# Cross-attention V projected directly in token-major layout, part of the input-weight split moved to accumulating DMAs, background-work quota adjusted

A Trainium2 kernel in Tile, reviewed for correctness before it was run.

## The reference

~~~python
import math
import jax, jax.numpy as jnp
from jax import lax
import numpy as np
D_MODEL = 1024
BATCH = 1
SEQ = 1024
DEPTH = 1
N_MEM = 256
MIX_WIDTH = D_MODEL
DA_WIDTH = MIX_WIDTH // 2
CV_WIDTH = MIX_WIDTH - DA_WIDTH
DA_HEADS = 4
DA_VDIM = DA_WIDTH // DA_HEADS
DA_QKDIM = DA_VDIM // 2
ROT_DIM = DA_QKDIM // 4
ROPE_THETA = 500000.0
Q_BLOCK = 128
CV_KERNEL = 31
X_HEADS = 4
X_HEAD_DIM = D_MODEL // X_HEADS
D_FF = 2816
FFN_KERNEL = 3
EPS = 1e-6
Q_COLS = DA_HEADS * 2 * DA_QKDIM
K_COLS = DA_HEADS * 2 * DA_QKDIM
V_COLS = DA_HEADS * DA_VDIM
CV_COLS = 2 * CV_WIDTH
IN_COLS = Q_COLS + K_COLS + V_COLS + CV_COLS
kernel_name = "hybrid_diffattn_conformer_convffn_block"
def rmsnorm(x, g):
    xf = x.astype(jnp.float32)
    y = xf * lax.rsqrt(jnp.mean(xf * xf, axis=-1, keepdims=True) + EPS)
    return (y * g.astype(jnp.float32)).astype(x.dtype)
def layernorm(x, g, b):
    xf = x.astype(jnp.float32)
    mu = jnp.mean(xf, axis=-1, keepdims=True)
    var = jnp.mean(jnp.square(xf - mu), axis=-1, keepdims=True)
    y = (xf - mu) * lax.rsqrt(var + EPS)
    return (y * g.astype(jnp.float32) + b.astype(jnp.float32)).astype(x.dtype)
def causal_dwconv(x, w):
    k, c = w.shape
    return lax.conv_general_dilated(
        x, w[:, None, :].astype(x.dtype), window_strides=(1,),
        padding=[(k - 1, 0)], dimension_numbers=("NWC", "WIO", "NWC"),
        feature_group_count=c)
def partial_rope(t, positions):
    half = ROT_DIM // 2
    inv_freq = ROPE_THETA ** (-jnp.arange(0, ROT_DIM, 2, dtype=jnp.float32) / ROT_DIM)
    ang = positions.astype(jnp.float32)[..., None] * inv_freq
    cos = jnp.cos(ang)[:, :, None, None, :]
    sin = jnp.sin(ang)[:, :, None, None, :]
    tf = t.astype(jnp.float32)
    t1, t2, rest = tf[..., :half], tf[..., half:ROT_DIM], tf[..., ROT_DIM:]
    out = jnp.concatenate([t1 * cos - t2 * sin, t2 * cos + t1 * sin, rest], axis=-1)
    return out.astype(t.dtype)
def diff_attention(q, k, v, lam):
    b, h, _, s, d = q.shape
    dv = v.shape[-1]
    nblk = s // Q_BLOCK
    scale = 1.0 / math.sqrt(d)
    qb = q.reshape(b, h, 2, nblk, Q_BLOCK, d).transpose(3, 0, 1, 2, 4, 5)
    kpos = jnp.arange(s)
    def one_block(args):
        q_blk, i = args
        sc = jnp.einsum("bhcqd,bhckd->bhcqk", q_blk, k).astype(jnp.float32) * scale
        qpos = i * Q_BLOCK + jnp.arange(Q_BLOCK)
        mask = kpos[None, :] <= qpos[:, None]
        sc = jnp.where(mask, sc, -jnp.inf)
        p = jax.nn.softmax(sc, axis=-1)
        a = p[:, :, 0] - lam * p[:, :, 1]
        return jnp.einsum("bhqk,bhkv->bhqv", a.astype(v.dtype), v)
    out = lax.map(one_block, (qb, jnp.arange(nblk)))
    return out.transpose(1, 0, 3, 2, 4).reshape(b, s, h, dv)
def hybrid_mixer(h, positions, layer_idx, w_in, lam_q1, lam_k1, lam_q2, lam_k2,
                 subln_g, cv_dw_w, cv_dw_b, cv_ln_g, cv_ln_b, w_out):
    b, s, _ = h.shape
    proj = jnp.einsum("bsd,dc->bsc", h, w_in)
    o1 = Q_COLS
    o2 = o1 + K_COLS
    o3 = o2 + V_COLS
    q = proj[..., :o1].reshape(b, s, DA_HEADS, 2, DA_QKDIM)
    k = proj[..., o1:o2].reshape(b, s, DA_HEADS, 2, DA_QKDIM)
    v = proj[..., o2:o3].reshape(b, s, DA_HEADS, DA_VDIM)
    u = proj[..., o3:]
    q = partial_rope(q, positions).transpose(0, 2, 3, 1, 4)
    k = partial_rope(k, positions).transpose(0, 2, 3, 1, 4)
    v = v.transpose(0, 2, 1, 3)
    lam_init = 0.8 - 0.6 * math.exp(-0.3 * layer_idx)
    lam = (jnp.exp(jnp.sum(lam_q1.astype(jnp.float32) * lam_k1.astype(jnp.float32)))
           - jnp.exp(jnp.sum(lam_q2.astype(jnp.float32) * lam_k2.astype(jnp.float32)))
           + lam_init)
    a = diff_attention(q, k, v, lam)
    a = rmsnorm(a, subln_g) * (1.0 - lam_init)
    a = a.reshape(b, s, DA_WIDTH)
    c = u[..., :CV_WIDTH] * jax.nn.sigmoid(u[..., CV_WIDTH:])
    c = causal_dwconv(c, cv_dw_w) + cv_dw_b.astype(c.dtype)
    c = jax.nn.silu(layernorm(c, cv_ln_g, cv_ln_b))
    y = jnp.concatenate([a, c], axis=-1)
    return jnp.einsum("bsc,cd->bsd", y, w_out)
def cross_attention(h, m, w_cq, w_ckv, w_co):
    b, s, _ = h.shape
    q = jnp.einsum("bsd,de->bse", h, w_cq).reshape(b, s, X_HEADS, X_HEAD_DIM)
    kv = jnp.einsum("bmd,de->bme", m, w_ckv)
    k = kv[..., :D_MODEL].reshape(b, m.shape[1], X_HEADS, X_HEAD_DIM)
    v = kv[..., D_MODEL:].reshape(b, m.shape[1], X_HEADS, X_HEAD_DIM)
    sc = jnp.einsum("bshd,bmhd->bhsm", q, k).astype(jnp.float32) / math.sqrt(X_HEAD_DIM)
    p = jax.nn.softmax(sc, axis=-1).astype(v.dtype)
    o = jnp.einsum("bhsm,bmhd->bshd", p, v).reshape(b, s, D_MODEL)
    return jnp.einsum("bse,ed->bsd", o, w_co)
def conv_ffn(h, w_up, ffn_dw_w, w_down):
    up = jnp.einsum("bsd,df->bsf", h, w_up)
    up = causal_dwconv(up, ffn_dw_w)
    z = jax.nn.silu(up[..., :D_FF]) * up[..., D_FF:]
    return jnp.einsum("bsf,fd->bsd", z, w_down)
def setup_inputs(seed: int = 0) -> dict:
    key = jax.random.key(seed)
    ks = jax.random.split(key, 24)
    f32 = jnp.float32
    def nrm(k, shape, scale):
        return jax.random.normal(k, shape, f32) * scale
    def gain(k, shape):
        return 1.0 + 0.02 * jax.random.normal(k, shape, f32)
    L = DEPTH
    return {
        "x": jax.random.normal(ks[0], (BATCH, SEQ, D_MODEL), f32),
        "mem": jax.random.normal(ks[1], (BATCH, N_MEM, D_MODEL), f32),
        "positions": jnp.broadcast_to(jnp.arange(SEQ, dtype=jnp.int32), (BATCH, SEQ)),
        "norm_mix_g": gain(ks[2], (L, D_MODEL)),
        "w_in": nrm(ks[3], (L, D_MODEL, IN_COLS), D_MODEL ** -0.5),
        "lam_q1": nrm(ks[4], (L, DA_QKDIM), 0.1),
        "lam_k1": nrm(ks[5], (L, DA_QKDIM), 0.1),
        "lam_q2": nrm(ks[6], (L, DA_QKDIM), 0.1),
        "lam_k2": nrm(ks[7], (L, DA_QKDIM), 0.1),
        "subln_g": gain(ks[8], (L, DA_VDIM)),
        "cv_dw_w": nrm(ks[9], (L, CV_KERNEL, CV_WIDTH), CV_KERNEL ** -0.5),
        "cv_dw_b": nrm(ks[10], (L, CV_WIDTH), 0.02),
        "cv_ln_g": gain(ks[11], (L, CV_WIDTH)),
        "cv_ln_b": nrm(ks[12], (L, CV_WIDTH), 0.02),
        "w_out": nrm(ks[13], (L, MIX_WIDTH, D_MODEL), MIX_WIDTH ** -0.5),
        "norm_cross_g": gain(ks[14], (L, D_MODEL)),
        "norm_mem_g": gain(ks[15], (L, D_MODEL)),
        "w_cq": nrm(ks[16], (L, D_MODEL, D_MODEL), D_MODEL ** -0.5),
        "w_ckv": nrm(ks[17], (L, D_MODEL, 2 * D_MODEL), D_MODEL ** -0.5),
        "w_co": nrm(ks[18], (L, D_MODEL, D_MODEL), D_MODEL ** -0.5),
        "norm_ffn_g": gain(ks[19], (L, D_MODEL)),
        "w_up": nrm(ks[20], (L, D_MODEL, 2 * D_FF), D_MODEL ** -0.5),
        "ffn_dw_w": nrm(ks[21], (L, FFN_KERNEL, 2 * D_FF), FFN_KERNEL ** -0.5),
        "w_down": nrm(ks[22], (L, D_FF, D_MODEL), D_FF ** -0.5),
        "norm_final_g": gain(ks[23], (D_MODEL,)),
    }
def reference(x, mem, positions, norm_mix_g, w_in, lam_q1, lam_k1, lam_q2, lam_k2,
              subln_g, cv_dw_w, cv_dw_b, cv_ln_g, cv_ln_b, w_out,
              norm_cross_g, norm_mem_g, w_cq, w_ckv, w_co,
              norm_ffn_g, w_up, ffn_dw_w, w_down, norm_final_g):
    h = x
    for l in range(DEPTH):
        h = h + hybrid_mixer(rmsnorm(h, norm_mix_g[l]), positions, l, w_in[l],
                             lam_q1[l], lam_k1[l], lam_q2[l], lam_k2[l], subln_g[l],
                             cv_dw_w[l], cv_dw_b[l], cv_ln_g[l], cv_ln_b[l], w_out[l])
        h = h + cross_attention(rmsnorm(h, norm_cross_g[l]), rmsnorm(mem, norm_mem_g[l]),
                                w_cq[l], w_ckv[l], w_co[l])
        h = h + conv_ffn(rmsnorm(h, norm_ffn_g[l]), w_up[l], ffn_dw_w[l], w_down[l])
    return rmsnorm(h, norm_final_g)
_drawn_inputs = setup_inputs
def setup_inputs(seed=0):
    import zlib
    import numpy as np
    out = dict(_drawn_inputs(seed))
    spreads = {}
    factors = {'lam_k1': 3.477,
     'lam_q2': 3.695,
     'subln_g': 5.307,
     'cv_dw_b': 3.702,
     'cv_ln_g': 6.04,
     'cv_ln_b': 7.25,
     'norm_cross_g': 8.0,
     'norm_mem_g': 8.0,
     'norm_ffn_g': 4.362,
     'norm_final_g': 2.909}
    for name, (base, spread) in spreads.items():
        noise = np.random.default_rng([zlib.crc32(name.encode()), seed]).standard_normal(out[name].shape)
        drawn = base * np.exp(spread * noise) if base else spread * noise
        out[name] = __import__('jax').numpy.asarray(drawn.astype(out[name].dtype))
    for name, factor in factors.items():
        out[name] = (out[name] * factor).astype(out[name].dtype)
    return out
~~~

## The kernel before

This version passed the check below.

Parts that the change does not touch are left out, as marked.

~~~python
import math
from contextlib import ExitStack
import concourse.bass as bass
import concourse.tile as tile
from concourse import mybir
from concourse.masks import make_identity
from concourse._compat import with_exitstack
F32 = mybir.dt.float32
F32R = mybir.dt.float32r
BF16 = mybir.dt.bfloat16
I32 = mybir.dt.int32
AF = mybir.ActivationFunctionType
ALU = mybir.AluOpType
AX = mybir.AxisListType
PSUM = bass.MemoryType.PSUM
DRAM = bass.MemoryType.DRAM
P = 128
S = 1024
D = 1024
KT = D // P
NB = S // P
HALF = 512
N_MEM = 256
NH = 4
DV = 128
QK = 64
CV_K = 31
XH = 4
XD = 256
FT = 22
EPS = 1e-6
LAM_INIT = 0.8 - 0.6 * math.exp(-0.3 * 0)
NEG = -1.0e30
MAGIC = 1.5 * 2.0 ** 23
_COLS = {}
# ... lines 36 to 40 left out
NVEC = _n
# ... lines 42 to 47 left out
def hybrid_block_kernel(ctx: ExitStack, tc: tile.TileContext, xT, memT, pos, vecs, lams, ropec,
                        wi, wv, wo, wq, wkv, wc, wu, wd, gfin, outT, outB):
    nc = tc.nc
    cp = ctx.enter_context(tc.tile_pool(name="cp", bufs=1))
    sm_ = ctx.enter_context(tc.tile_pool(name="sm", bufs=2))
    pq = ctx.enter_context(tc.tile_pool(name="pq", bufs=8))
    pt = ctx.enter_context(tc.tile_pool(name="pt", bufs=26))
    pw = [ctx.enter_context(tc.tile_pool(name="pw", bufs=2))]
    big_scope = ExitStack()
    big = [big_scope.enter_context(tc.tile_pool(name="big", bufs=2, space=PSUM))]
    bank_scope = ExitStack()
    mbank_scope = ExitStack()
    mbank = mbank_scope.enter_context(tc.tile_pool(name="mbank", bufs=1, space=PSUM))
    bank = [bank_scope.enter_context(tc.tile_pool(name="bank", bufs=3, space=PSUM))]
    dr = ctx.enter_context(tc.tile_pool(name="dr", bufs=1, space=DRAM))
# ... lines 63 to 66 left out
    def R():
        return pt.tile([P, S], F32R, tag="t", name=nm("r"))
    def Q(dt=F32):
        return pq.tile([P, S], dt, tag="q", name=nm("q"))
    def T(dt=F32):
        return pt.tile([P, S], dt, tag="t", name=nm("t"))
    def BIG():
        return big[0].tile([P, S], F32, tag="big", name=nm("big"))
    def BK():
        return bank[0].tile([P, HALF], F32, tag="bk", name=nm("bk"))
    def MB():
        return mbank.tile([P, HALF], F32, tag="mb", name=nm("mb"))
    def small(w, tag="s", bufs=4):
        return sm_.tile([P, w], F32, tag=f"{tag}{w}", name=nm("s"), bufs=bufs)
    def halfT(dt=F32):
        return sm_.tile([P, HALF], dt, tag="half", name=nm("half"), bufs=5)
    def ACC():
        return sm_.tile([P, S], F32, tag="acc", name=nm("acc"), bufs=1)
    def f(ap):
        return ap.bitcast(F32)
    ident = cp.tile([P, P], F32, name="ident")
    make_identity(nc, ident)
    identb = cp.tile([P, P], BF16, name="identb")
    nc.vector.tensor_copy(out=identb, in_=ident)
    maskb = cp.tile([P, P], BF16, name="maskb")
    nc.gpsimd.memset(maskb, 0.0)
    nc.gpsimd.affine_select(out=maskb, in_=maskb, pattern=[[-1, P]], compare_op=ALU.is_ge,
                            fill=NEG, base=0, channel_multiplier=1)
    ones = cp.tile([P, 1], F32, name="ones")
    nc.vector.memset(ones, 1.0)
    mhalf = cp.tile([P, 8], F32, name="mhalf")
    nc.vector.memset(mhalf, -0.5)
    vec = cp.tile([P, NVEC], F32, name="vec")
    warm = cp.tile([P, HALF], BF16, name="warm")
    nc.vector.memset(warm, 1.0)
    act0 = cp.tile([P, 1], F32, name="act0")
    nc.scalar.activation(act0, ones, AF.Square)
    wps = BK()
    for _ in range(9):
        nc.tensor.matmul(wps, warm[:, :P], warm, start=True, stop=True)
    def vcol(name, i=0):
        o, w = _COLS[name]
        return vec[:, o + i:o + i + 1]
    def w4(w, i):
        return w[i].rearrange("p k m -> p (k m)")
    seq = []
    in_order = [12, 8, 0, 1, 13, 9, 2, 3, 14, 10, 4, 5, 6, 7, 15, 11]
    for m in in_order:
        seq.append(("in", m, w4(wi, m), "r"))
    for i in range(4):
        seq.append(("v", i, w4(wv, i), "r"))
    for m in range(16):
        seq.append(("kv", m, w4(wkv, m), "r"))
    for m in range(8):
        seq.append(("out", m, w4(wo, m), "r"))
    for m in range(8):
        seq.append(("cq", m, w4(wq, m), "r"))
    for m in range(8):
        seq.append(("co", m, w4(wc, m), "r"))
    FIN = list(range(FT - 4, FT))
    n_front = len(seq)
    for p_ in range(FT):
        seq.append(("dn", p_, wd[p_], "rd"))
    index = {(a, b): i for i, (a, b, _, _) in enumerate(seq)}
    prepped = {}
    wpos = [0]
    wend = [n_front]
    loaded = []
    def load_w():
        kind, m, src, mode = seq[wpos[0]]
        wpos[0] += 1
        raw = pw[0].tile([P, S], F32, tag="raw", name=nm("raw"), bufs=3)
        nc.sync.dma_start(out=raw, in_=src)
        loaded.append((kind, m, mode, raw))
    def split_w():
        kind, m, mode, raw = loaded.pop(0)
        if mode == "rd":
            hi, lo = R(), R()
        else:
            hi = pw[0].tile([P, S], F32R, tag="whi", name=nm("whi"), bufs=2)
            lo = pw[0].tile([P, S], F32R, tag="wlo", name=nm("wlo"), bufs=2)
        nc.scalar.copy(out=hi, in_=raw)
        nc.vector.tensor_tensor(out=lo, in0=raw, in1=f(hi), op=ALU.subtract)
        prepped[(kind, m)] = (hi, lo)
    def need(kind, m, ahead=None):
        if ahead is None:
            ahead = 1
        load_to(index[(kind, m)] + ahead)
        return prepped.pop((kind, m))
    def load_to(i):
        while wpos[0] <= min(i, wend[0] - 1):
            load_w()
            split_w()
    def mm3(out, w, x, start, stop, **kw):
        (wh, wl), (xh, xl) = w, x
        nc.tensor.matmul(out, wh, xl, start=start, stop=False, **kw)
        nc.tensor.matmul(out, wl, xh, start=False, stop=False, **kw)
        nc.tensor.matmul(out, wh, xh, start=False, stop=stop, **kw)
    def hs(h):
        return slice(h * HALF, (h + 1) * HALF)
    def bs(b):
        return slice(b * P, (b + 1) * P)
    def proj(w, xs, ks=None, kmajor=True):
        ks = list(range(KT)) if ks is None else list(ks)
        ps = BIG()
        loops = [(k, h) for k in ks for h in range(2)] if kmajor else [(k, h) for h in range(2) for k in ks]
        for k, h in loops:
            mm3(ps[:, hs(h)], (w[0][:, bs(k)], w[1][:, bs(k)]), xs(k, h), k == ks[0], k == ks[-1])
        return ps
    def split(src, hi, lo, scale=None):
        if scale is None:
            nc.scalar.copy(out=hi, in_=src)
            nc.vector.tensor_tensor(out=lo, in0=src, in1=f(hi), op=ALU.subtract)
        else:
            nc.scalar.mul(hi, src, scale)
            nc.vector.scalar_tensor_tensor(out=lo, in0=src, scalar=scale, in1=f(hi), op0=ALU.mult, op1=ALU.subtract)
    def rstd(src, n, dim):
        t = small(n)
        nc.vector.tensor_scalar(out=t, in0=src, scalar1=1.0 / dim, scalar2=EPS, op0=ALU.mult, op1=ALU.add)
        r = small(n)
        nc.gpsimd.tensor_tensor(out=r, in0=t, in1=mhalf[:, :n], op=ALU.pow)
        return r
    def stats(acc, blocks, dim):
        ps = BK()
        n = len(blocks)
        for i, tb in enumerate(blocks):
            nc.tensor.matmul(ps[:, i:i + 1], acc[:, bs(tb)], ones, start=True, stop=True)
        return rstd(ps[:, :n], n, dim)
    def bcast(out, r, n):
        for tb in range(n):
            nc.tensor.matmul(out[:, bs(tb)], r[:, tb:tb + 1].to_broadcast([P, P]), ident, start=True, stop=True)
    def square_into(acc, src, first, sl=slice(0, S)):
        if first:
            nc.scalar.activation(acc[:, sl], src, AF.Square)
        else:
            w = sl.stop - sl.start
            sq = T() if w == S else halfT()
            nc.scalar.activation(sq[:, :w], src, AF.Square)
            nc.vector.tensor_tensor(out=acc[:, sl], in0=acc[:, sl], in1=sq[:, :w], op=ALU.add)
    xr = [Q() for _ in range(KT)]
    first = []
    for i in range(2):
        kind, m, src, _ = seq[wpos[0]]
        wpos[0] += 1
        raw = pw[0].tile([P, S], F32, tag="raw", name=nm("raw"), bufs=3)
        whi = pw[0].tile([P, S], F32R, tag="whi", name=nm("whi"), bufs=2)
        wlo = pw[0].tile([P, S], F32R, tag="wlo", name=nm("wlo"), bufs=2)
        first.append((src, raw, whi, wlo))
        prepped[(kind, m)] = (whi, wlo)
    def wload(i, c):
        src, raw, _, _ = first[i]
        nc.sync.dma_start(out=raw[:, c * 256:(c + 1) * 256], in_=src[:, c * 256:(c + 1) * 256])
    def xload(k, sl):
        nc.sync.dma_start(out=xr[k][:, sl], in_=xT[bs(k), sl])
    wload(0, 0)
    xload(0, hs(0))
    nc.sync.dma_start(out=vec, in_=vecs)
    xload(0, hs(1))
    wload(1, 0)
    xload(1, hs(0))
    xload(1, hs(1))
    for c in range(1, 4):
        wload(0, c)
        xload(2 * c, slice(0, S))
        wload(1, c)
        xload(2 * c + 1, slice(0, S))
    lamt = sm_.tile([P, HALF], F32, tag="half", name="lamt", bufs=5)
    nc.sync.dma_start(out=lamt[:, :256].rearrange("p (a b) -> p a b", a=4), in_=lams.partition_broadcast(P))
    post = cp.tile([P, 64], I32, name="post")
    nc.sync.dma_start(out=post, in_=bass.AP(tensor=pos.tensor, offset=pos.offset, ap=[[0, 8], [64, 16], [1, 64]]))
    rc = cp.tile([P, 1], F32, name="rc")
    nc.sync.dma_start(out=rc, in_=ropec)
    xs = [(R(), R()) for _ in range(KT)]
    def wsplit(i, c):
        _, raw, whi, wlo = first[i]
        cs = slice(c * 256, (c + 1) * 256)
        split(raw[:, cs], whi[:, cs], wlo[:, cs])
# ... lines 244 to 276 left out
    pc = cvx.enter_context(tc.tile_pool(name="pc", bufs=4))
    cv = [pc.tile([P, S], F32, tag="cv", name=nm("cv")) for _ in range(4)]
    po = cvx.enter_context(tc.tile_pool(name="po", bufs=3))
    def by_parity(ap):
        return ap.rearrange("p (n two) -> p two n", two=2)
    def halves(ap):
        return ap.rearrange("p (two n) -> p two n", two=2)
    def conv31(ct, src):
        o, _ = _COLS["taps"]
        xe, xo = src[:, hs(0)], src[:, hs(1)]
# ... lines 287 to 313 left out
    def rope_tables():
# ... lines 315 to 317 left out
        def t_(dt=F32):
            cnt_[0] += 1
            return scr[:, (cnt_[0] - 1) * n:cnt_[0] * n]
        def rnd(src, scale, dst):
            nc.vector.tensor_scalar(out=dst, in0=src, scalar1=scale, scalar2=MAGIC, op0=ALU.mult, op1=ALU.add)
            nc.vector.tensor_scalar(out=dst, in0=dst, scalar1=-MAGIC, scalar2=None, op0=ALU.add)
# ... lines 324 to 331 left out
        for e in (20, 10, 0):
# ... lines 333 to 337 left out
            nc.vector.scalar_tensor_tensor(out=tail, in0=r_, scalar=cc, in1=tail, op0=ALU.mult, op1=ALU.add)
            yield
        nc.vector.scalar_tensor_tensor(out=tail, in0=ang, scalar=1.0 / (2.0 * math.pi), in1=tail, op0=ALU.mult, op1=ALU.add)
        rnd(acc_a, 1.0, r_)
        nc.vector.tensor_tensor(out=acc_a, in0=acc_a, in1=r_, op=ALU.subtract)
        nc.vector.tensor_tensor(out=acc_b, in0=acc_b, in1=tail, op=ALU.add)
        nc.vector.tensor_tensor(out=acc_a, in0=acc_a, in1=acc_b, op=ALU.add)
        yield
        res = []
        for shift in (0.0, 0.25):
            u = t_()
            nc.vector.tensor_scalar(out=u, in0=acc_a, scalar1=shift, scalar2=None, op0=ALU.add)
            rnd(u, 1.0, r_)
            nc.vector.tensor_tensor(out=u, in0=u, in1=r_, op=ALU.subtract)
            nc.vector.tensor_scalar(out=u, in0=u, scalar1=2.0 * math.pi, scalar2=3.1415925, op0=ALU.mult, op1=ALU.min)
            nc.vector.tensor_scalar(out=u, in0=u, scalar1=-3.1415925, scalar2=None, op0=ALU.max)
            res.append(u)
            yield
        sn, cs, ns = t_(), t_(), t_()
        nc.scalar.activation(sn, res[0], AF.Sin)
        nc.scalar.activation(cs, res[1], AF.Sin)
        nc.vector.tensor_scalar(out=ns, in0=sn, scalar1=-1.0, scalar2=None, op0=ALU.mult)
        tab = dr.tile([3, 8, S], F32, name="tab")
        flat = tab.rearrange("a f (g t) -> a (f g) t", g=16)
        nc.sync.dma_start(out=flat[0], in_=ns)
        nc.sync.dma_start(out=flat[1], in_=sn)
        nc.sync.dma_start(out=flat[2], in_=cs)
        yield
        nc.sync.dma_start(out=cos_t.rearrange("p t -> p t"), in_=tab[2:3].to_broadcast([16, 8, S]))
        nc.sync.dma_start(out=sin_t.rearrange("p t -> p t"),
                            in_=tab[0:2].rearrange("a f t -> (a f) t").unsqueeze(0).to_broadcast([8, 16, S]))
        yield
    cos_t, sin_t = T(), T()
    bg.append(rope_tables())
    SWAP = [j ^ 8 for j in range(32)]
    def rope(tiles):
# ... lines 374 to 383 left out
    neglam = cp.tile([P, 1], F32, name="neglam")
    lp = lamt[:, 256:384].rearrange("p (a b) -> p a b", a=2)
    lv = lamt[:, :256].rearrange("p (a b) -> p a b", a=4)
    le = cp.tile([P, 2], F32, name="le")
    nc.vector.tensor_tensor(out=lp, in0=lv[:, 0:4:2, :], in1=lv[:, 1:4:2, :], op=ALU.mult)
    nc.vector.tensor_reduce(out=le, in_=lp, axis=AX.X, op=ALU.add)
    nc.scalar.activation(le, le, AF.Exp)
    nc.vector.tensor_tensor(out=neglam, in0=le[:, 1:2], in1=le[:, 0:1], op=ALU.subtract)
    nc.vector.tensor_scalar(out=neglam, in0=neglam, scalar1=-LAM_INIT, scalar2=None, op0=ALU.add)
    tsum = cp.tile([P, 4, 15], F32, name="tsum")
    o_ = _COLS["taps"][0]
    tv = vec[:, o_:o_ + 4 * CV_K].rearrange("p (c k) -> p c k", c=4)[:, :, 1:].rearrange("p c (i two) -> p c i two", two=2)
    nc.vector.tensor_tensor(out=tsum, in0=tv[:, :, :, 0], in1=tv[:, :, :, 1], op=ALU.add)
    g08 = cp.tile([P, 1], F32, name="g08")
    nc.vector.tensor_scalar(out=g08, in0=vcol("subln"), scalar1=1.0 - LAM_INIT, scalar2=None, op0=ALU.mult)
    rx = None
    qk = [None] * 8
    def gate(c, ps):
        sg = T()
        nc.vector.tensor_tensor(out=halves(sg), in0=by_parity(ps),
                                in1=by_parity(rxb), op=ALU.mult)
        nc.scalar.activation(sg, sg, AF.Sigmoid)
        nc.vector.tensor_tensor(out=halves(sg), in0=halves(sg), in1=by_parity(rxb), op=ALU.mult)
        return sg
    def gated(c, ps, sg):
        nc.vector.tensor_tensor(out=halves(sg), in0=by_parity(ps), in1=halves(sg), op=ALU.mult)
        bg.append(conv31(c, sg))
    def qk_out(m, parts):
        t = Q()
        for sl, ps in parts:
            nc.vector.scalar_tensor_tensor(out=t[:, sl], in0=ps, scalar=1.0 / math.sqrt(QK) if m < 4 else 1.0,
                                           in1=rxb[:, sl], op0=ALU.mult, op1=ALU.mult)
        qk[m] = t
    NBG = 6
    with tc.manual_schedule(engines={mybir.EngineType.PE}):
        w, w2 = need("in", 12), need("in", 8, 0)
        ps, ps2 = BIG(), BIG()
        turns = 5
        pair = ((ps, w), (ps2, w2))
        order = [(k, i) for k in range(turns) for i in range(2)] + [(k, i) for i in range(2) for k in range(turns, KT)]
        for k, i in order:
            p_, w_ = pair[i]
            for h in range(2):
                mm3(p_[:, hs(h)], (w_[0][:, bs(k)], w_[1][:, bs(k)]), xs_in(k, h), k == 0, k == KT - 1)
        acc = ACC()
        with tc.issue_after(after.ins):
            for k in range(KT):
                square_into(acc, xr[k], k == 0)
        w = need("in", 0)
        ps3 = [MB(), BK()]
        for k in range(KT):
            for h in range(2):
                mm3(ps3[h], (w[0][:, bs(k)], w[1][:, bs(k)]), xs_in(k, h), k == 0, k == KT - 1)
            if k == 2:
                rx = stats(acc, range(NB), D)
            if k == 4:
                for h in range(2):
                    b = BK()
                    bcast(b, rx[:, 4 * h:4 * h + 4], 4)
                    nc.scalar.copy(out=rxb[:, hs(h)], in_=b)
    gated(0, ps2, gate(0, ps))
    qk_out(0, [(hs(0), ps3[0]), (hs(1), ps3[1])])
    sg = None
    for m in in_order[3:]:
        w = need("in", m)
        ps = proj(w, xs_in)
        if m >= 12:
# ... lines 451 to 453 left out
        else:
            qk_out(m, [(slice(0, S), ps)])
            if m % 4 == 3:
                rope(qk[m - 3:m + 1])
        run_bg(NBG)
    vsb = [T() for _ in range(4)]
    def vproj():
        b0, b1 = BIG(), BIG()
        banks = [b0[:, hs(0)], b0[:, hs(1)], b1[:, hs(0)], b1[:, hs(1)], BK(), BK(), BK(), MB()]
        for i in range(4):
            w = need("v", i)
            for tb in (4, 5, 6, 7, 0, 1, 2, 3) if i == 0 else range(NB):
                for kk in range(2):
                    k = 2 * i + kk
                    mm3(banks[tb], (xs[k][0][:, bs(tb)], xs[k][1][:, bs(tb)]), (w[0][:, hs(kk)], w[1][:, hs(kk)]),
                        k == 0, k == KT - 1)
            if i == 0 or i == 2:
                next(prep)
            if i < 3:
                run_bg(NBG)
        for tb in range(NB):
            nc.scalar.mul(vsb[tb // 2][:, hs(tb % 2)], banks[tb], rx[:, tb:tb + 1])
    kv_dr = dr.tile([XH, 2, P, S], F32, name="kv_dr")
    kvc = {}
    def kcols(k):
        return slice((k % 4) * N_MEM, (k % 4 + 1) * N_MEM)
    def mem_prep():
        memr = []
        for j in range(2):
            t = pw[0].tile([P, S], F32, tag="raw", name=nm("memr"), bufs=3)
            nc.sync.dma_start(out=t.rearrange("p (k t) -> p k t", k=4),
                              in_=memT[j * 512:(j + 1) * 512].rearrange("(k p) t -> p k t", p=P))
            memr.append(t)
        sq = ACC()
        nc.scalar.activation(sq, memr[0], AF.Square)
        for half in range(2):
            t = halfT()
            nc.scalar.activation(t, memr[1][:, hs(half)], AF.Square)
            nc.vector.tensor_tensor(out=sq[:, hs(half)], in0=sq[:, hs(half)], in1=t, op=ALU.add)
        for k in range(KT):
            nc.scalar.mul(memr[k // 4][:, kcols(k)], memr[k // 4][:, kcols(k)], vcol("g_mem", k))
        nc.scalar.activation(act0, sq[:, :1], AF.Exp, scale=0.0)
        mgh, mgl = [R() for _ in range(2)], [R() for _ in range(2)]
        yield
        for j in range(2):
            split(memr[j], mgh[j], mgl[j])
        yield
        mss = BK()
        for tb in range(2):
            for j in range(4):
                nc.tensor.matmul(mss[:, tb:tb + 1], sq[:, j * N_MEM + tb * P:][:, :P], ones, start=j == 0, stop=j == 3)
        rmem = rstd(mss[:, :2], 2, D)
        yield
        mb_ps = BK()
        bcast(mb_ps, rmem, 2)
        rmb = sm_.tile([P, N_MEM], F32, tag="rmb", name="rmb", bufs=1)
        nc.scalar.copy(out=rmb, in_=mb_ps[:, :N_MEM])
        kvc.update(mg=(mgh, mgl), r=rmem, rb=rmb)
        yield
    def mem_kv(u):
        mgh, mgl = kvc["mg"]
        kf = halfT()
        kt = R()
        ps = MB()
        for ct in range(2):
            w = need("kv", 2 * u + ct)
            for k in range(KT):
                mm3(ps[:, ct * N_MEM:(ct + 1) * N_MEM], (w[0][:, bs(k)], w[1][:, bs(k)]),
                    (mgh[k // 4][:, kcols(k)], mgl[k // 4][:, kcols(k)]), k == 0, k == KT - 1)
                if k % 2 == 1:
                    yield 0.65
        if u < 4:
            rmb = kvc["rb"]
            nc.vector.tensor_tensor(out=kf.rearrange("p (c t) -> p c t", c=2), in0=ps.rearrange("p (c t) -> p c t", c=2),
                                    in1=rmb.unsqueeze(1).to_broadcast([P, 2, N_MEM]), op=ALU.mult)
        else:
            nc.scalar.copy(out=kf, in_=ps)
        if u < 4:
            split(kf, kt[:, hs(0)], kt[:, hs(1)])
            nc.sync.dma_start(out=kv_dr[u % 4, u // 4], in_=f(kt))
        else:
            lanes.append(mem_turn(u, kf, kt))
    def mem_turn(u, kf, kt):
        rmem = kvc["r"]
        yield
        yield
        b = TB()
        for j in range(2):
            for ct in range(2):
                nc.tensor.transpose(b[:, bs(2 * j + ct)], kf[:, bs(2 * ct + j)], ident)
        for j in range(2):
            c = slice(j * N_MEM, (j + 1) * N_MEM)
            nc.scalar.mul(kt[:, c], b[:, c], rmem[:, j:j + 1])
        for j in range(2):
            c = slice(j * N_MEM, (j + 1) * N_MEM)
            nc.vector.scalar_tensor_tensor(out=kt[:, HALF + c.start:HALF + c.stop], in0=b[:, c], scalar=rmem[:, j:j + 1],
                                           in1=f(kt[:, c]), op0=ALU.mult, op1=ALU.subtract)
        nc.sync.dma_start(out=kv_dr[u % 4, u // 4], in_=f(kt))
        yield
    yatt = [None] * NH
    s0 = {}
    avs = {}
    busy = [False]
    hl = {}
    def qk_split(h):
        nq = (0, 2, 2, 4)[h]
        t = [Q(F32R) if i < nq else R() for i in range(6)]
        ks, qd, ql = t[:2], t[2:4], t[4:]
        rows = (slice(0, 64), slice(64, P))
        for c in range(2):
            r, r_ = rows[c], rows[1 - c]
            split(qk[h][r], qd[c][r], ql[c][r])
            nc.sync.dma_start(out=f(qd[c][r_]), in_=f(qd[c][r]))
            nc.sync.dma_start(out=f(ql[c][r_]), in_=f(ql[c][r]))
        yield
        for c in range(2):
            r, r_ = rows[c], rows[1 - c]
            nc.scalar.copy(out=ks[c][r], in_=qk[4 + h][r])
            nc.vector.tensor_tensor(out=ks[c][r_], in0=qk[4 + h][r], in1=f(ks[c][r]), op=ALU.subtract)
        yield
        hl[h] = ks, qd, ql
    def scores(u, cs):
        h, qb = u["h"], u["qb"]
        nk = (qb + 1) * P
        ks, qd, ql = hl[h]
        cuts = [0, 384, 640] if nk == 640 else [*range(0, nk, HALF), nk]
        for n0, n1 in zip(cuts, cuts[1:]):
            for c in cs:
                nc.tensor.matmul(u["ps"][c][:, n0:n1], ql[c][:, bs(qb)], ks[c][:, n0:n1], start=True, stop=False)
                nc.tensor.matmul(u["ps"][c][:, n0:n1], qd[c][:, bs(qb)], ks[c][:, n0:n1], start=False, stop=n1 < nk)
        for c in cs:
            nc.tensor.matmul(u["ps"][c][:, nk - P:nk], identb, maskb, start=False, stop=True)
    def span(u):
        return BIG()[:, P:] if u["qb"] == 4 else BIG()
    def maxima(u, c):
        nk = (u["qb"] + 1) * P
        src = u["ps"][c][:, :nk] if c is not None else u["both"].rearrange("p (s k) -> p s k", s=2)[:, :, :nk]
        out = u["nmx"][:, c:c + 1] if c is not None else u["nmx"]
        nc.vector.tensor_reduce(out=out, in_=src, axis=AX.X, op=ALU.max, negate=True)
    last_exp = [None]
    def expo(u, c):
# ... lines 595 to 597 left out
    def start_unit(h, qb):
        nk = (qb + 1) * P
        if (h, qb // 4) not in s0:
            s0[(h, qb // 4)] = small(4, "s0", 4)
        u = {"h": h, "qb": qb, "sums": small(2, "sums", 6), "nmx": small(2, "nmx", 6)}
        if nk <= HALF:
            both = BIG()
            t = T()
            u.update(both=both, ps=[both[:, hs(0)], both[:, hs(1)]], p=[t[:, :nk], t[:, HALF:HALF + nk]])
        else:
            u.update(both=None, ps=[None, None], p=[None, None])
# ... lines 609 to 618 left out
    def turn(u, part):
# ... lines 620 to 624 left out
        if n <= 0:
            return
        b = TB()
        for j in range(n):
            nc.tensor.transpose(b[:, bs(j)], u["p"][0][:, bs(j0 + j)], ident)
        nc.scalar.copy(out=u["at"][:, j0 * P:(j0 + n) * P], in_=b[:, :n * P])
    obuf = {}
    def weigh(u):
        h, qb = u["h"], u["qb"]
        key = (h, qb // 4)
        if key not in obuf:
            obuf[key] = [po.tile([P, HALF], F32, tag="o", name=nm("o")), small(4, "ss", 3), 0]
        o, ss, _ = obuf[key]
        av = TB()[:, :P]
        for j in range(qb + 1):
            nc.tensor.matmul(av, u["at"][:, bs(j)], vsb[j // 2][:, (j % 2) * HALF + h * P:][:, :P],
                             start=j == 0, stop=j == qb)
        c = qb % 4
        nc.scalar.copy(out=o[:, bs(c)], in_=av)
        junk = po.tile([P, P], F32, tag="junk", name=nm("junk"), bufs=1)
        nc.scalar.activation(junk, av, AF.Square, accum_out=ss[:, c:c + 1])
# ... lines 646 to 648 left out
    def sub_norm(h, half):
# ... lines 650 to 657 left out
        nc.vector.tensor_tensor(out=o.rearrange("p (b d) -> p b d", b=4), in0=o.rearrange("p (b d) -> p b d", b=4),
                                in1=r1.unsqueeze(2).to_broadcast([P, 4, P]), op=ALU.mult)
        yield
        if yatt[h] is None:
            yatt[h] = (R(), R())
        for _ in range(3):
            yield
        b = TB()
        for i in range(4):
            nc.tensor.transpose(b[:, bs(i)], o[:, bs(i)], ident)
        split(b, yatt[h][0][:, hs(half)], yatt[h][1][:, hs(half)], scale=g08)
        yield
    yconv = [None] * 4
    normed = [0]
    def conv_in(tb):
        b = TB()
        for ct in range(4):
            nc.tensor.transpose(b[:, bs(ct)], cv[ct][:, bs(tb)], ident)
        dst = halfT()
        nc.scalar.copy(out=dst, in_=b)
        yield
        st = small(6, "bst", 3)
        nc.vector.bn_stats(out=st, in_=dst)
        mv = small(2, "bmv", 3)
        nc.vector.bn_aggr(out=mv, in_=st)
        r, nb = small(1, "cr", 3), small(1, "nb", 3)
        nc.gpsimd.tensor_scalar(out=r, in0=mv[:, 1:2], scalar1=EPS, scalar2=None, op0=ALU.add)
        nc.gpsimd.tensor_tensor(out=r, in0=r, in1=mhalf[:, :1], op=ALU.pow)
        nc.gpsimd.tensor_scalar(out=nb, in0=mv[:, 0:1], scalar1=r, scalar2=-1.0, op0=ALU.mult, op1=ALU.mult)
        nc.vector.tensor_scalar(out=dst, in0=dst, scalar1=r, scalar2=nb, op0=ALU.mult, op1=ALU.add)
        for _ in range(4):
            yield
        b = TB()
        for ct in range(4):
            nc.tensor.transpose(b[:, bs(ct)], dst[:, bs(ct)], ident)
        for ct in range(4):
            if ct < 2:
                nc.vector.tensor_scalar(out=cv[ct][:, bs(tb)], in0=b[:, bs(ct)], scalar1=vcol("ln_g", ct),
                                        scalar2=vcol("ln_b", ct), op0=ALU.mult, op1=ALU.add)
            else:
                nc.scalar.activation(cv[ct][:, bs(tb)], b[:, bs(ct)], AF.Identity, scale=vcol("ln_g", ct), bias=vcol("ln_b", ct))
        normed[0] += 1
        yield
    def conv_act():
        for ct in range(4):
            with tc.issue_after(last_exp[0].ins):
                nc.scalar.activation(cv[ct], cv[ct], AF.Silu)
            hi, lo = R(), Q(F32R)
            nc.scalar.copy(out=by_parity(hi), in_=halves(cv[ct]))
            nc.vector.tensor_tensor(out=by_parity(lo), in0=halves(cv[ct]),
                                    in1=by_parity(f(hi)), op=ALU.subtract)
            yconv[ct] = (hi, lo)
            yield
    prep = mem_prep()
    vproj()
    next(prep)
    next(prep)
    run_bg(NBG)
    bank_scope.close()
    abank_scope = ExitStack()
    abank = abank_scope.enter_context(tc.tile_pool(name="abank", bufs=1, space=PSUM))
    def TB():
        return abank.tile([P, HALF], F32, tag="tb", name=nm("tb"), bufs=3)
    lanes = []
    def advance():
        for g in list(lanes):
            if next(g, StopIteration) is StopIteration:
                lanes.remove(g)
    fillers = []
    credit = [0.0]
    def fill(t):
        credit[0] += t
        while credit[0] > 0 and fillers:
            d = next(fillers[0], None)
            if d is None:
                fillers.pop(0)
                break
            credit[0] -= d
        if not fillers:
            credit[0] = 0.0
    def own(u, o, w):
        t = 0.0
        if u:
            t += (u[1] + 1) * 0.213 + 0.1
        if o:
            t += (o[1] + 1) * 0.107
        if w:
            t += (w[1] + 1) * 0.213
        return t
    QBS = [7, 0, 6, 1, 5, 2, 4, 3]
    plan = [(h, qb) for h in range(NH) for qb in QBS]
    n = len(plan)
    units = []
    run_bg(1000)
    fillers += [mem_kv(i) for i in range(8)]
    conv_next = 0
    acted = False
    CSTEP, CEVERY = 10, 1.5
    T0, T1, TS = 4.5, 3.25, 8
    LT, LW = 2, 4
    for _ in qk_split(0):
        pass
    with tc.manual_schedule(engines={mybir.EngineType.PE}):
        for _ in range(2):
            fill(2.6)
            advance()
        for step in range(n + LW):
            pick = lambda i: plan[i] if 0 <= i < n else None
            rest = max(0.0, (T0 if step < TS else T1) - own(pick(step), pick(step - LT), pick(step - LW)))
            o = units[step - LT] if 0 <= step - LT < n else None
            wu_ = units[step - LW] if 0 <= step - LW < n else None
            u = None
            if step < n:
                u = start_unit(*plan[step])
                units.append(u)
                if u["both"] is not None:
                    scores(u, (0, 1))
                    maxima(u, None)
                else:
                    u["ps"][0] = span(u)
                    scores(u, (0,))
                    maxima(u, 0)
# ... lines 780 to 783 left out
            if u:
                if u["both"] is not None:
                    expo(u, 0)
                    expo(u, 1)
# ... lines 788 to 794 left out
            fill(rest / 3)
            if u and u["both"] is None:
                u["ps"][1] = span(u)
                scores(u, (1,))
# ... lines 799 to 803 left out
            if o:
                turn(o, 1)
            if step % 8 == 4 and step < 24:
                lanes.append(qk_split(step // 8 + 1))
            if step >= CSTEP + conv_next * CEVERY and conv_next < NB:
                lanes.append(conv_in(conv_next))
                conv_next += 1
            if step >= n and normed[0] == NB and not acted:
                acted = True
                lanes.append(conv_act())
        while lanes or fillers or conv_next < NB or not acted:
            if conv_next < NB:
                lanes.append(conv_in(conv_next))
                conv_next += 1
            elif normed[0] == NB and not acted:
                acted = True
                lanes.append(conv_act())
            fill(2.0)
            advance()
# ... lines 823 to 825 left out
    bank[0] = bank2_scope.enter_context(tc.tile_pool(name="bank2", bufs=4, space=PSUM))
# ... lines 827 to 830 left out
    h_dr = dr.tile([KT, P, S], F32, name="h_dr")
# ... lines 832 to 834 left out
    groups = ([0, 1, 2], [4, 5, 6, 7], [3])
    ws = [need("out", 0, 0), need("out", 1, 0)]
    for ks in groups:
        for m in range(2):
            for k in ks:
                for h in range(2):
                    mm3(two[m][:, hs(h)], (ws[m][0][:, bs(k)], ws[m][1][:, bs(k)]), xs_out(k, h), k == groups[0][0], k == groups[-1][-1])
    for m in range(8):
        res = Q()
# ... lines 844 to 861 left out
    p2 = ctx.enter_context(tc.tile_pool(name="p2", bufs=5))
    def T2(dt=F32):
        return p2.tile([P, S], dt, tag="t2", name=nm("t2"))
# ... lines 865 to 966 left out
    h2_dr = dr.tile([KT, P, S], F32, name="h2_dr")
    acc = ACC()
    xb = {n: [None] * 4 for n in ("b11", "n1", "b21", "b22", "n2", "t3", "t4")}
    xg = []
    def unit(src, own=None):
        u = R() if own is None else own
        split(src, u[:, hs(0)], u[:, hs(1)])
        return u
    raws, wts, pairs = {}, {}, {}
    def w_load(p_):
# ... lines 977 to 979 left out
        for k in range(2):
            raw = pw[0].tile([P, S], F32, tag="raw", name=nm("uraw"), bufs=3)
# ... lines 982 to 985 left out
    def WU():
        tag = ("t2", "t2", "whi", "wlo", "t2", "whi", "wlo")[wcount[0] % 7]
        wcount[0] += 1
        return T2(F32R) if tag == "t2" else pw[0].tile([P, S], F32R, tag=tag, name=nm("wu"), bufs=2)
# ... lines 990 to 1059 left out
    ub = u_scope.enter_context(tc.tile_pool(name="ub", bufs=8, space=PSUM, reuse_waits="tile"))
    def UB():
        return ub.tile([P, HALF], F32, tag="ub", name=nm("ub"))
    z_dr = dr.tile([FT, P, S], F32, name="z_dr")
# ... lines 1064 to 1161 left out
    def down_prep():
# ... lines 1163 to 1167 left out
        for m in range(8):
            h2.append(T())
            nc.sync.dma_start(out=h2[m], in_=h2_dr[m])
    def need_(kind, m):
        load_to(index[(kind, m)])
    def down_first():
# ... lines 1174 to 1212 left out
    big[0] = ctx.enter_context(tc.tile_pool(name="big2", bufs=2, space=PSUM, reuse_waits="tile"))
    bank[0] = ctx.enter_context(tc.tile_pool(name="bank3", bufs=4, space=PSUM, reuse_waits="tile"))
# ... lines 1215 to 1225 left out
    def final():
# ... lines 1227 to 1233 left out
        def spread(sl, r):
            rb = BK()
            bcast(rb, r, (sl.stop - sl.start) // P)
            return rb
        def write(sl, rb):
            w = sl.stop - sl.start
            g = S // w
# ... lines 1241 to 1314 left out
def kernel(**inputs):
# ... lines 1316 to 1320 left out
    I = {k: _np.asarray(v) for k, v in inputs.items()}
    def mtiles(w):
        K, M = w.shape
# ... lines 1324 to 1360 left out
    for name, a in arr.items():
        a = _np.ascontiguousarray(a)
        arrays[f"in_{name}_dram"] = a
        args[name] = nc.dram_tensor(f"in_{name}_dram", a.shape, _mybir.dt.from_np(a.dtype), kind="ExternalInput").ap()
    args["outT"] = nc.dram_tensor("out_0_dram", (D, HALF), F32, kind="ExternalOutput").ap()
    args["outB"] = nc.dram_tensor("out_1_dram", (HALF, D), F32, kind="ExternalOutput").ap()
# ... lines 1367 to 1371 left out
~~~

## The change

The memory V projection now uses the memory scaled by `g_mem` as the stationary operand, so V comes out with tokens on partitions and the later PE transposes disappear. V weights are therefore loaded as eight "vm" tiles, each holding four K-blocks of one head's 256 columns. For most input-projection weights the low half of the hi/lo split is formed by writing `-hi` on ScalarE and adding the raw weight with an accumulating GpSimd DMA, which takes that work off VectorE. The freed VectorE time is used by raising `NBG` from 6 to 8.

~~~diff
--- before.py
+++ after.py
@@ -114,10 +114,12 @@
     for m in in_order:
         seq.append(("in", m, w4(wi, m), "r"))
     for i in range(4):
         seq.append(("v", i, w4(wv, i), "r"))
-    for m in range(16):
+    for m in range(8):
         seq.append(("kv", m, w4(wkv, m), "r"))
+    for i in range(8):
+        seq.append(("vm", i, [wkv[8 + 2 * (i // 2) + c][:, 4 * (i % 2):4 * (i % 2) + 4] for c in range(2)], "r"))
     for m in range(8):
         seq.append(("out", m, w4(wo, m), "r"))
     for m in range(8):
         seq.append(("cq", m, w4(wq, m), "r"))
@@ -135,9 +137,13 @@
     def load_w():
         kind, m, src, mode = seq[wpos[0]]
         wpos[0] += 1
         raw = pw[0].tile([P, S], F32, tag="raw", name=nm("raw"), bufs=3)
-        nc.sync.dma_start(out=raw, in_=src)
+        if kind == "vm":
+            for c in range(2):
+                nc.sync.dma_start(out=raw.rearrange("p (k c m) -> p k c m", k=4, c=2)[:, :, c], in_=src[c])
+        else:
+            nc.sync.dma_start(out=raw, in_=src)
         loaded.append((kind, m, mode, raw))
     def split_w():
         kind, m, mode, raw = loaded.pop(0)
         if mode == "rd":
@@ -145,9 +151,13 @@
         else:
             hi = pw[0].tile([P, S], F32R, tag="whi", name=nm("whi"), bufs=2)
             lo = pw[0].tile([P, S], F32R, tag="wlo", name=nm("wlo"), bufs=2)
         nc.scalar.copy(out=hi, in_=raw)
-        nc.vector.tensor_tensor(out=lo, in0=raw, in1=f(hi), op=ALU.subtract)
+        if kind == "in" and m not in in_order[:4]:
+            nc.scalar.mul(lo, f(hi), -1.0)
+            nc.gpsimd.dma_start(out=f(lo), in_=raw, accum_op=ALU.add)
+        else:
+            nc.vector.tensor_tensor(out=lo, in0=raw, in1=f(hi), op=ALU.subtract)
         prepped[(kind, m)] = (hi, lo)
     def need(kind, m, ahead=None):
         if ahead is None:
             ahead = 1
@@ -413,9 +423,9 @@
         for sl, ps in parts:
             nc.vector.scalar_tensor_tensor(out=t[:, sl], in0=ps, scalar=1.0 / math.sqrt(QK) if m < 4 else 1.0,
                                            in1=rxb[:, sl], op0=ALU.mult, op1=ALU.mult)
         qk[m] = t
-    NBG = 6
+    NBG = 8
     with tc.manual_schedule(engines={mybir.EngineType.PE}):
         w, w2 = need("in", 12), need("in", 8, 0)
         ps, ps2 = BIG(), BIG()
         turns = 5
@@ -509,9 +519,9 @@
         rmb = sm_.tile([P, N_MEM], F32, tag="rmb", name="rmb", bufs=1)
         nc.scalar.copy(out=rmb, in_=mb_ps[:, :N_MEM])
         kvc.update(mg=(mgh, mgl), r=rmem, rb=rmb)
         yield
-    def mem_kv(u):
+    def mem_k(u):
         mgh, mgl = kvc["mg"]
         kf = halfT()
         kt = R()
         ps = MB()
@@ -521,36 +531,34 @@
                 mm3(ps[:, ct * N_MEM:(ct + 1) * N_MEM], (w[0][:, bs(k)], w[1][:, bs(k)]),
                     (mgh[k // 4][:, kcols(k)], mgl[k // 4][:, kcols(k)]), k == 0, k == KT - 1)
                 if k % 2 == 1:
                     yield 0.65
-        if u < 4:
-            rmb = kvc["rb"]
-            nc.vector.tensor_tensor(out=kf.rearrange("p (c t) -> p c t", c=2), in0=ps.rearrange("p (c t) -> p c t", c=2),
-                                    in1=rmb.unsqueeze(1).to_broadcast([P, 2, N_MEM]), op=ALU.mult)
-        else:
-            nc.scalar.copy(out=kf, in_=ps)
-        if u < 4:
-            split(kf, kt[:, hs(0)], kt[:, hs(1)])
-            nc.sync.dma_start(out=kv_dr[u % 4, u // 4], in_=f(kt))
-        else:
-            lanes.append(mem_turn(u, kf, kt))
-    def mem_turn(u, kf, kt):
+        rmb = kvc["rb"]
+        nc.vector.tensor_tensor(out=kf.rearrange("p (c t) -> p c t", c=2), in0=ps.rearrange("p (c t) -> p c t", c=2),
+                                in1=rmb.unsqueeze(1).to_broadcast([P, 2, N_MEM]), op=ALU.mult)
+        split(kf, kt[:, hs(0)], kt[:, hs(1)])
+        nc.sync.dma_start(out=kv_dr[u, 0], in_=f(kt))
+    def mem_v(u):
+        mgh, mgl = kvc["mg"]
         rmem = kvc["r"]
-        yield
-        yield
-        b = TB()
-        for j in range(2):
-            for ct in range(2):
-                nc.tensor.transpose(b[:, bs(2 * j + ct)], kf[:, bs(2 * ct + j)], ident)
+        kf = halfT()
+        kt = R()
+        ps = MB()
+        for t in range(2):
+            w = need("vm", 2 * u + t)
+            for j in range(4):
+                k = 4 * t + j
+                c = slice(j * N_MEM, (j + 1) * N_MEM)
+                for tb in range(2):
+                    m = slice(j * N_MEM + tb * P, j * N_MEM + (tb + 1) * P)
+                    mm3(ps[:, tb * N_MEM:(tb + 1) * N_MEM], (mgh[t][:, m], mgl[t][:, m]), (w[0][:, c], w[1][:, c]),
+                        k == 0 and tb == 0, k == KT - 1, skip_group_check=True)
+                yield 0.71
+        nc.scalar.copy(out=kf, in_=ps)
         for j in range(2):
             c = slice(j * N_MEM, (j + 1) * N_MEM)
-            nc.scalar.mul(kt[:, c], b[:, c], rmem[:, j:j + 1])
-        for j in range(2):
-            c = slice(j * N_MEM, (j + 1) * N_MEM)
-            nc.vector.scalar_tensor_tensor(out=kt[:, HALF + c.start:HALF + c.stop], in0=b[:, c], scalar=rmem[:, j:j + 1],
-                                           in1=f(kt[:, c]), op0=ALU.mult, op1=ALU.subtract)
-        nc.sync.dma_start(out=kv_dr[u % 4, u // 4], in_=f(kt))
-        yield
+            split(kf[:, c], kt[:, c], kt[:, HALF + c.start:HALF + c.stop], scale=rmem[:, j:j + 1])
+        nc.sync.dma_start(out=kv_dr[u, 1], in_=f(kt))
     yatt = [None] * NH
     s0 = {}
     avs = {}
     busy = [False]
@@ -748,9 +756,9 @@
     plan = [(h, qb) for h in range(NH) for qb in QBS]
     n = len(plan)
     units = []
     run_bg(1000)
-    fillers += [mem_kv(i) for i in range(8)]
+    fillers += [mem_k(i) for i in range(4)] + [mem_v(i) for i in range(4)]
     conv_next = 0
     acted = False
     CSTEP, CEVERY = 10, 1.5
     T0, T1, TS = 4.5, 3.25, 8
~~~

## The check

The check is the build for the chip, then a run in the instruction-level simulator with its race detector on. The run must end, and the outputs must be finite and agree with the reference within bounds. The ways it can end:

A. it passes
B. a data race: two accesses to the same memory (SBUF, PSUM or DRAM) that nothing orders, a PSUM bank conflict among them
C. a semaphore race: a wait that different increments can meet, or an increment or clear that is not ordered with a wait and can change what the wait sees
D. deadlock or hang: instructions wait on each other for ever, whether the build finds the cycle, the simulator stops, or the run times out
E. NaN or inf turns up in an output or on the way
F. wrong values: finite, but they differ from the reference by more than the check allows
G. a read of memory that was never written or still holds another tile's data, or an access out of bounds
H. the build refuses the kernel: no space, an operand or instruction that the hardware rules do not allow, or a check of the builder such as low-precision accumulation
I. the chip stops the program with an error

## The review, before the run

**1. Accumulating DMA in `split_w`.** `nc.scalar.mul(lo, f(hi), -1.0)` writes the whole tile before `nc.gpsimd.dma_start(out=f(lo), in_=raw, accum_op=ALU.add)` reads and rewrites it.
- Order: both are tracked accesses to the same tile, so the DMA waits for ScalarE and the matmuls wait for the DMA. The next load into that `raw` slot waits until the DMA has read it.
- Legality: the Trainium skill's page "DMA: Bandwidth & Descriptors" ties accumulation to GpSimd-issued DMAs, which this is. Both sides are fp32, so there is no cast. Each destination element is named once and a row is 1024 elements.
- Numerics: `-hi` is exact, and `raw - hi` is a small residue, exact in fp32. The DMA does not round to F32R. With a significand of about 12 bits the residue already fits, and otherwise only a second-order term moves.
- F32R tiles written by DMA through an F32 view already occur in `qk_split`, for example `nc.sync.dma_start(out=f(qd[c][r_]), ...)`. What remains open is whether the builder treats the accumulating form differently.
- `in_order[:4]` is 12, 8, 0, 1. Tiles 12 and 8 go through `first`, and 0 and 1 keep VectorE, so the first manually scheduled PE block never requests an accumulated tile. Twelve tiles take the new path.

**2. PSUM written-bits in `mem_v`.** Two column groups share one bank, `ps = MB()`, and are interleaved over k.
- Only `k == 0 and tb == 0` sets start. The page "PSUM — Partial Sum Buffer" says that start clears the bits of the whole 2 KiB bank on the quadrants written, here all four.
- The first `tb == 1` product therefore overwrites, and its second and third products add. No later start occurs, so neither sum is lost.
- Bits left by `mem_k` in columns 256 to 511 are cleared by the same start. `skip_group_check=True` reaches each matmul through the `**kw` of `mm3`.

**3. Layout of V.**
- Entry i uses `wkv[8 + 2 * (i // 2) + c]`, K-blocks 4(i%2) to 4(i%2)+3. The destination view puts block j, half c at column 256j + 128c, and the two DMAs cover all 1024 columns.
- `mem_v` reads `w[:, 256j:256j+256]` against `mgh[t]` columns 256j + 128tb, so k = 4t + j agrees on both operands.
- The output has tokens of block tb on partitions and the head's 256 columns at 256·tb. The old transposes produced the same layout. The scale `rmem[:, j:j + 1]` is per token, so it is right on partitions.
- `kv_dr[u, 1]` equals the former `kv_dr[u % 4, u // 4]` for units 4 to 7.

**4. Weight stream.** The sequence keeps sixteen memory entries: kv 0–7, then vm 0–7. The fillers consume them in exactly that order. `need` keeps one tile ahead, within two `whi`/`wlo` slots and three `raw` slots.

**5. Slots and deadlock under manual PE order.**
- `mb` has one slot. In `mem_v` it is freed by the ScalarE copy into `kf`, which needs a `half` slot out of five.
- If lanes advance once per step, `conv_in` tiles start at steps 11, 13, 14, 16, 17 and so on, and live about five steps. At most four are live, and one `kf` makes five.
- `kf` is now freed by the split without any PE work, earlier than with the removed transposes.
- Filler time rises from 41.6 to 20.8 + 22.7 = 43.5 units, so `mgh`/`mgl` stay in the 26-slot pool slightly longer. The final loop still drains the fillers.

**6. `NBG = 8`.** More background steps run in program order before `rope` needs its tables, and gate tiles are released sooner. No consumer moves ahead of its producer.

**7. Space.** No tile is added. Visible pools total about 206 KiB per partition, consistent with the roughly 208 KiB left once the descriptor scratch is reserved, so the GpSimd DMA should have its ring.

**Least trust:** the accumulating DMA into an F32R matmul operand, for a builder rule on producers. Next is slot pressure in the omitted background code.

A 0.82, B 0.03, C 0.01, D 0.04, E 0.01, F 0.03, G 0.02, H 0.03, I 0.01

Forecast: A.

## The result

The version passed the check. It also gave the right result on a Trainium2 chip.

## Which parts matter

Each of these was run through the same check:

- the change without its part at lines 149 to 149 (from `nc.vector.tensor_tensor(out=lo, in0=raw, in1=f(hi), op=ALU.subtract)`) of the kernel before: passed the check

## Why

**Accumulating DMA in `split_w`.** `nc.scalar.mul(lo, f(hi), -1.0)` fills the whole `lo` tile, and `nc.gpsimd.dma_start(out=f(lo), in_=raw, accum_op=ALU.add)` then reads and rewrites it. Both name the same tile in program order, so the generated semaphores place the DMA after ScalarE and the matmuls after the DMA. The `raw` slot is not refilled until the DMA has read it.

The value stays right because negating `hi` is exact and the add gives `raw - hi`, which the VectorE line also computes. Dropping the `mul` would add the weight to bytes never written, or to an older tile. Leaving out the `-1.0` would give `raw + hi`.

The change with the VectorE subtract put back here also passed. Both ways of forming `lo` therefore meet the check, and the rest of the change does not depend on this part.

**One start per bank in `mem_v`.** The two token blocks share `ps = MB()`, at columns 0 to 255 and 256 to 511, and alternate inside the loop over `k`. The flag is `k == 0 and tb == 0`. By the Trainium skill's page "PSUM — Partial Sum Buffer", a start clears the written-bits of the whole 2 KiB bank on the quadrants written, which here is all 128 partitions.

The first `tb == 1` product thus finds clear bits and overwrites. Every later product adds.

The small slip would be a plain `k == 0`. The start for `tb == 1` would come after the three products of `tb == 0` at `k == 0` and clear their bits. The next `tb == 0` product, at `k == 1`, would overwrite, and block 0 of the K sum would be lost with no error (not run). The old loop could start each column group because `ct` was outermost, so one group was complete before the other began.

**Layout.** Entry i of `"vm"` takes column tiles `8 + 2 * (i // 2) + c` and K-blocks from `4 * (i % 2)`. The destination view puts block j, half c at column 256j + 128c. `mem_v` reads the weights at 256j and `mgh[t]` at 256j + 128tb, so both operands belong to `k = 4 * t + j`.

The old code transposed `kf[:, bs(2 * ct + j)]` into `b[:, bs(2 * j + ct)]`, which put tokens on partitions and token block j at 256j. The new product lands in the same place without the transpose. `rmem[:, j:j + 1]` is one value per token and so still one per partition. `kv_dr[u, 1]` is the old `kv_dr[u % 4, u // 4]` for units 4 to 7.

**Two loads into one tile.** The two `"vm"` DMAs write the c = 0 and c = 1 columns, 512 each, and together cover all 1024. The ScalarE copy of `raw` waits for both. With only one of them, half the tile would be stale or NaN (not run).

**Stream order.** Eight `"kv"` and eight `"vm"` entries replace sixteen `"kv"` entries. The fillers ask for kv 0–7 and then vm 0–7, the order of `seq`.

**Slots.** `mb` has one slot, freed in `mem_v` by the copy into `kf`, which needs one of five `half` slots. If the lanes advance once per step, at most four `conv_in` tiles are live, so `kf` makes five. The split now frees `kf` with no PE work. The old path held it until the transposes in `mem_turn`.

**Not settled.** `NBG = 8` and the `mem_v` rewrite were not run apart from each other. The slot count rests on `advance()` calls in lines left out, and nothing printed here shows its margin.

## On a chip

This version also gave the right result on a Trainium2 chip, which does not by itself settle repeatability: a good run does not try every timing of the accumulating DMA against its neighbours. The page "DMA: Bandwidth & Descriptors" says such a DMA reads its destination and writes it later with nothing holding the bytes in between, and here the semaphores around `lo` close that gap.

## The review in hindsight

The forecast was right. The deciding steps were the trace of the written-bits, "The first `tb == 1` product therefore overwrites, and its second and third products add", and the column check that ends in "The old transposes produced the same layout". The first covers the place where the new loop order would lose a sum. The second covers the place where an index slip would give finite wrong values.

The accumulating DMA was named as the place of least trust. It held, and the run without it passed as well, so the caution there was reasonable but not decisive.

One unsupported premise lies in the numerics: "With a significand of about 12 bits the residue already fits" puts forward a width for F32R that nothing shown gives. The argument did not need it: `-hi` is exact, the add forms the same difference as the subtract it replaces, and the same sentence of the review goes on to cover a residue that does not fit F32R.

The slot count in section 5 was properly made conditional on one advance per step.

## What to carry to other kernels

When a loop over the contraction is moved outside a loop over column groups of one PSUM bank, recheck the start flags: while several groups are open in one bank on the same quadrants, no matmul after the first one issued there may carry one until all of them are complete, since a later start clears the bits of every open group on the quadrants it writes; check also that the groups use disjoint columns. When a transpose is removed by swapping stationary and moving operands, write out old and new column indices for each block, and check that a per-token scale still falls on partitions. When a DMA accumulates, find the instruction that first fills its whole destination and check that it names the same tile, that the DMA waits for it, and that every reader waits for the DMA.
